# A change to a kernel

A Trainium2 kernel in raw Bass. Each change is traced through the code before it is run; then its result is given, and at the end why.

## The inputs

From the reference program:

~~~python
D_MODEL = 1024
BATCH = 1
SEQ = 512
DEPTH = 1
HGRN_HEADS = 4
HGRN_DK = 128
HGRN_DV = 128
HGRN_WIDTH = HGRN_HEADS * HGRN_DV
HGRN_CHUNK = 64
ATT_HEADS = 8
ATT_DH = 64
ATT_WIDTH = ATT_HEADS * ATT_DH
IDX_HEADS = 8
IDX_DIM = 64
TOPK_MAX = 256
Q_BLOCK = 128
N_BUCKETS = 32
MAX_DISTANCE = 128
MIX_WIDTH = HGRN_WIDTH + ATT_WIDTH
FFN_HIDDEN = -(-8 * D_MODEL // (3 * 256)) * 256
EPS = 1e-6
PROJ_SIZES = (HGRN_HEADS * HGRN_DK,
              HGRN_HEADS * HGRN_DK,
              HGRN_WIDTH,
              HGRN_WIDTH,
              ATT_WIDTH,
              ATT_WIDTH,
              ATT_WIDTH,
              IDX_HEADS * IDX_DIM,
              IDX_DIM,
              IDX_HEADS)
PROJ_TOTAL = sum(PROJ_SIZES)
PROJ_SPLITS = tuple(int(v) for v in np.cumsum(PROJ_SIZES)[:-1])
kernel_name = "hymba_hgrn2_dsa_sandwich_block"
_drawn_inputs = setup_inputs
def setup_inputs(seed: int = 0) -> dict:
    key = jax.random.key(seed)
    ks = jax.random.split(key, 14)
    f32 = jnp.float32
    n = lambda k, shape, s: jax.random.normal(k, shape, f32) * s
    return {
        "x": n(ks[0], (BATCH, SEQ, D_MODEL), 1.0),
        "w_in": n(ks[1], (DEPTH, D_MODEL, PROJ_TOTAL), D_MODEL ** -0.5),
        "lb_logits": n(ks[2], (DEPTH + 1, HGRN_HEADS * HGRN_DK), 0.5),
        "hgrn_gnorm": 1.0 + n(ks[3], (DEPTH, HGRN_DV), 0.1),
        "rel_bias": n(ks[4], (N_BUCKETS, ATT_HEADS), 0.5),
        "w_o": n(ks[5], (DEPTH, MIX_WIDTH, D_MODEL), MIX_WIDTH ** -0.5),
        "norm_pre_mix": 1.0 + n(ks[6], (DEPTH, D_MODEL), 0.1),
        "norm_post_mix": 1.0 + n(ks[7], (DEPTH, D_MODEL), 0.1),
        "norm_pre_ffn": 1.0 + n(ks[8], (DEPTH, D_MODEL), 0.1),
        "norm_post_ffn": 1.0 + n(ks[9], (DEPTH, D_MODEL), 0.1),
        "w_gate": n(ks[10], (DEPTH, D_MODEL, FFN_HIDDEN), D_MODEL ** -0.5),
        "w_up": n(ks[11], (DEPTH, D_MODEL, FFN_HIDDEN), D_MODEL ** -0.5),
        "w_down": n(ks[12], (DEPTH, FFN_HIDDEN, D_MODEL), FFN_HIDDEN ** -0.5),
    }
def setup_inputs(seed=0):
    import zlib
    import numpy as np
    out = dict(_drawn_inputs(seed))
    spreads = {}
    factors = {}
    for name, (base, spread) in spreads.items():
        noise = np.random.default_rng([zlib.crc32(name.encode()), seed]).standard_normal(out[name].shape)
        drawn = base * np.exp(spread * noise) if base else spread * noise
        out[name] = __import__('jax').numpy.asarray(drawn.astype(out[name].dtype))
    for name, factor in factors.items():
        out[name] = (out[name] * factor).astype(out[name].dtype)
    return out
~~~

## The kernel

This version passes the check below. Parts that the changes do not touch are left out, as marked.

~~~python
from contextlib import ExitStack
import numpy as np
import concourse.bass as bass
from concourse import mybir
P = 128
F32 = mybir.dt.float32
F32R = mybir.dt.float32r
U32 = mybir.dt.uint32
ALU = mybir.AluOpType
ACT = mybir.ActivationFunctionType
HEADS_A, DK = 4, 128
HEADS_B, DH = 8, 64
# ... lines 13 to 25 left out
def hymba_layer(nc, x, w_in, lb_logits, hgrn_gnorm, rel_bias, w_o, norm_pre_mix, norm_post_mix,
                norm_pre_ffn, norm_post_ffn, w_gate, w_up, w_down, onehot, out):
    _, S, D = x.shape
    F = w_gate.shape[2]
    TB = S // P
    KT = D // P
    FT = F // P
    W = HEADS_A * DK
    TOP = min(TOPK_MAX, S // 4)
    assert (S, D, W, TB, KT, FT, TOP) == (512, 1024, 512, 4, 8, 22, 128)
# ... lines 36 to 39 left out
    grow = nc.dram_tensor("bias_row", [HEADS_B, S + P], F32, kind="Internal").ap()
    vscr = nc.dram_tensor("odd_v_rows", [TB // 2, P, W], F32, kind="Internal").ap()
    vmir = nc.dram_tensor("odd_v_rows_mirror", [TB // 2, P, W], F32, kind="Internal").ap()
    gscr = nc.dram_tensor("bias_by_distance", [HEADS_B, P, NEAR + P], F32, kind="Internal").ap()
    SEG = {"f": W, "q": 0, "i": 2 * W, "g": 3 * W, "aq": 4 * W, "ak": 5 * W, "av": 6 * W, "iq": 7 * W}
    chunks = [("iq", 0), ("iq", 1), ("ikw", 0)]
    chunks += [(s, c) for s in ("f", "q", "i", "av", "g", "aq", "ak") for c in range(2)]
# ... lines 47 to 49 left out
    for c in range(FT // 2):
        chunks += [("gate", c), ("up", c)]
    J_DN = len(chunks)
    chunks += [("down", c) for c in range(FT // 2)]
    NCH = len(chunks)
    IKW = DH + HEADS_B
# ... lines 56 to 62 left out
    LEVELS = [1, 2, 4, 8, 16, 32, 64]
    G_L0 = first_group["i"] + 1
    LEVEL_AT = {G_L0 + l: l for l in range(len(LEVELS))}
    G_DIAG = G_L0 - 1
    G_ENDS, G_OFF, G_REC, G_YNORM, G_YTURN, G_YGATE = (G_L0 + len(LEVELS) + n for n in (0, 1, 2, 4, 8, 9))
    PAIRS = [(c, s) for c in range(TB) for s in range(c)]
    AHEAD = 3
    G_TOPK = first_group["f"] + 2
# ... lines 71 to 78 stand in the diff
    TURN_BANK = (4, 6, 4, 2)
    with ExitStack() as ctx:
        def sb(name, shape, dt=F32):
            return ctx.enter_context(nc.sbuf_tensor(name, shape, dt))
        def sem(name):
            return ctx.enter_context(nc.semaphore(name))
        PS = ctx.enter_context(nc.psum_tensor("PS", [P, 8, 512], F32))
        hT_hi = sb("hT_hi", [P, KT, S], F32R)
        hT_lo = sb("hT_lo", [P, KT, S], F32R)
        raw = sb("raw", [P, 2, CH])
        w_hi = sb("w_hi", [P, 2, CH], F32R)
        w_lo = sb("w_lo", [P, 2, CH], F32R)
        N1, N2 = FT * 2 * S, 7936
        low = ExitStack()
        A1 = low.enter_context(nc.sbuf_tensor("A1", [P, N1], F32))
        low.close()
        with ExitStack() as low:
            low.enter_context(nc.sbuf_tensor("A1_front", [P, 6144], F32))
            QK = low.enter_context(nc.sbuf_tensor("QK", [P, 3, HEADS_B, S], F32R))
        with ExitStack() as low:
            low.enter_context(nc.sbuf_tensor("A1_most", [P, 18432], F32))
            w_x = low.enter_context(nc.sbuf_tensor("w_x", [P, 2, CH], F32R))
        ff = sb("ff", [P, FT, 2, S], F32R)
        A2 = sb("A2", [P, N2])
        ident = sb("ident", [P, P])
        lmask = sb("lmask", [P, len(LEVELS), 2, 64])
        mirror = sb("mirror", [P, P])
        M0 = sb("M0", [P, P])
        iw = sb("iw", [P, TB, HEADS_B])
        ss = sb("ss", [P, 40])
        ms = sb("ms", [P, 40])
        rstd = sb("rstd", [P, 40])
        mhalf = sb("mhalf", [P, 16])
        lbt = sb("lbt", [P, 2, HEADS_A])
        lbw = sb("lbw", [P, 6, HEADS_A])
        gn = sb("gn", [P, 1])
        eB = sb("eB", [P, HEADS_A, TB])
        top8 = sb("top8", [P, 8])
# ... lines 117 to 123 stand in the diff
        gT, ya, av = a1(0, 2048), a1(2048, 2048), a1(4096, 2048)
        gain_row, ones_row, iwT = A1[0:1, 4096:5120], A1[0:1, 6144:6144 + P], a1(5120, 512)
        V = a1(6144, 2048)
        Z = [a1(8192, 2048), a1(10240, 2048)]
        A = a1(19456, 2048)
        Vn = a1(21504, 1024).rearrange("p (m n) -> p m n", m=2)
        Sd = a1(12288, 2048).rearrange("p (c n) -> p c n", c=TB)
        So = a1(14336, 3072).rearrange("p (i n) -> p i n", i=len(PAIRS))
        UX, LX = a1(17408, 512), a1(17920, 512)
        xin = a1(18432, 4096).rearrange("p (t d) -> p t d", t=TB)
        rl = [a1(18432, 512), a1(18944, 512), a1(3072, 512)]
        DOT_BANK = (4, 5, 7)
# ... lines 136 to 143 stand in the diff
        bT = A2[:, 4096:6144]
        DECAY = {1: bT}
        at = 2048
        for z in LEVELS[1:]:
            DECAY[z] = a1(at, 2048 // z)
            at += 2048 // z
        DECAY[P] = eB[:, :, :].rearrange("p h c -> p (h c)")
        oh_sb, tab, g_sb = A2[0:N_BUCKETS, 4096:4736], A2[0:N_BUCKETS, 4736:4744], A2[0:HEADS_B, 4768:5408]
        gain_mid = A2[:, 4096:6144].rearrange("p (a d) -> p a d", a=2)
        sig = [A2[:, 4096:4608], A2[:, 4608:5120]]
        fraw = [A2[:, 5120:5632], A2[:, 5632:6144]]
# ... lines 155 to 160 stand in the diff
        s_x = [sem(f"x_landed{t}") for t in range(TB)]
        s_gin = sem("gain_in_landed")
        s_ones = sem("row_of_ones")
        s_gps0 = sem("gain_in_psum")
        s_small = sem("small_landed")
        s_raw = [sem(f"raw_landed{i}") for i in range(2)]
        s_ikw = sem("ikw_raw_landed")
        s_hi_half = sem("first_w_hi_half")
# ... lines 169 to 220 left out
        s_yn = sem("hgrn_y_normed")
        s_yt = sem("hgrn_yT_psum")
        s_yg = sem("hgrn_yT_gated")
        s_bm = sem("bias_mask")
        s_qx = sem("query_lo_copied")
        s_qk = sem("logits_psum")
        s_nm = sem("neg_max")
        s_ex = sem("exp_done")
# ... lines 229 to 236 stand in the diff
        s_ylo = sem("attention_yT_lo_ready")
        s_mid = sem("x_and_gains_landed")
        s_wo = sem("mix_out_psum")
        s_x2 = sem("x2_ready")
        s_gu = sem("gate_up_psum")
        s_fs = sem("gate_sigmoid")
        s_fr = sem("ff_raw_ready")
        s_fhi = sem("ff_hi_ready")
# ... lines 245 to 249 left out
        def hb(t, h):
            return t[:, h * S:(h + 1) * S]
        def block_done(i):
            if not 0 <= i - PV_LAG < UNITS:
                return None
            b, h = unit_order[i - PV_LAG]
            return b if h == HEADS_B - 1 and b < TB - 1 else None
        def qk_bank(i):
            return 6 if i % 3 == 2 and i < LAST_KEYS else QK_BANK[i % 3]
        def ended(b):
            return unit_order.index((b, HEADS_B - 1)) + 1
# ... lines 261 to 267 left out
        def evacuated(eng, g):
            eng.wait_ge(s_ev[g % 4], g // 4 + 1)
        NORMS = [("in", t) for t in range(TB)] + [("hgrn", 0)]
        for t in range(TB):
            NORMS += [("mix", t), ("ffn", t)]
        NORMS += [("out", t) for t in range(TB)]
        def norm(kind, t):
            return NORMS.index((kind, t)) + 1
# ... lines 276 to 284 stand in the diff
            elif j < J_FF:
                eng.wait_ge(*((s_wo, TB) if j >= J_FF - 2 else (s_rows, j - J_WO + 1)))
            elif j < J_DN:
                eng.wait_ge(s_gu, 2 * (j - J_FF + 1))
            else:
                eng.wait_ge(s_rows, KT // 2 - 2 + j - J_DN + 1)
        def raw_src(j):
            kind, c = chunks[j]
            if kind == "ikw":
                return wi[:, 8 * W:8 * W + IKW].rearrange("(k p) n -> p k n", p=P)
# ... lines 295 to 297 left out
            if kind in ("i", "av"):
                return wi[c * 4 * P:(c + 1) * 4 * P, SEG[kind]:SEG[kind] + W].rearrange("(k p) n -> p k n", p=P)
# ... lines 300 to 309 left out
        def raw_landed(eng, j):
            if j == J_IKW:
                eng.wait_ge(s_ikw, 16)
            else:
                eng.wait_ge(s_raw[ring_of(j) % 2], 16 * (ring_of(j) // 2 + 1))
        W_SLOT = {J_FF - 1: 2, J_FF: 0, J_FF + 1: 1, J_FF + 2: 2}
        def w_slot(j):
            return W_SLOT.get(j, j % 2)
        def slot_free(eng, j):
            before = [i for i in range(j) if w_slot(i) == w_slot(j)]
# ... lines 320 to 326 stand in the diff
            return view(w_hi[:, w_slot(j), :], j), view(w_lo[:, w_slot(j), :], j)
        def view(t, j):
            kind = chunks[j][0]
            if kind == "ikw":
                return t[:, 0:KT * IKW].rearrange("p (k n) -> p k n", k=KT)
            return t.rearrange("p (k n) -> p k n", k={"wo": 2, "down": 2, "i": KT // 2, "av": KT // 2}.get(kind, KT))
        def upper(t, z, c=None):
            return t.rearrange("p (n u z) -> p n u z", u=2, z=z)
# ... lines 335 to 349 left out
        def _(sp):
# ... lines 351 to 361 left out
            for t in range(TB):
                for half in range(2):
                    c = slice(half * 512, (half + 1) * 512)
# ... lines 365 to 368 left out
        def _(pool):
            n_chain = [0]
            def link(ins):
                n_chain[0] += 1
                ins.then_inc(s_pool, 1)
                pool.wait_ge(s_pool, n_chain[0])
            def inv_of(col):
                pool.tensor_tensor(rstd[:, col:col + 1], ms[:, col:col + 1], mhalf[:, 0:1], ALU.pow).then_inc(s_rs, 1)
            def inv_root(col, n, width):
                link(pool.tensor_scalar(ms[:, col:col + n], ss[:, col:col + n], 1.0 / width, EPS, ALU.mult, ALU.add))
                pool.tensor_tensor(rstd[:, col:col + n], ms[:, col:col + n], mhalf[:, 0:n], ALU.pow).then_inc(s_rs, 1)
            link(pool.memset(ident[:, :], 0.0))
            pool.affine_select(out=ident[:, :], in_=ident[:, :], compare_op=ALU.not_equal, fill=1.0, base=0,
                               pattern=[[-1, P]], channel_multiplier=1).then_inc(s_const, 1)
            pool.memset(ones_row, 1.0).then_inc(s_ones, 1)
            link(pool.memset(mhalf[:, :], -0.5))
# ... lines 385 to 387 left out
            link(pool.memset(lmask[:, :, :, :], 1.0))
            for l, z in enumerate(LEVELS):
                for e, (first, step) in enumerate(((0, 1), (P - 1, -1))):
                    v = lmask[:, l, e, :].rearrange("p (n z) -> p n z", z=z)
                    link(pool.affine_select(out=v, in_=v, compare_op=ALU.is_ge, fill=0.0, base=first,
                                            pattern=[[-2 * z, 64 // z], [0, z]], channel_multiplier=step))
                    link(pool.affine_select(out=v, in_=v, compare_op=ALU.is_ge, fill=0.0, base=z - 1 - first,
                                            pattern=[[2 * z, 64 // z], [0, z]], channel_multiplier=-step))
            link(pool.memset(mirror[:, :], 0.0))
            link(pool.affine_select(out=mirror[:, :], in_=mirror[:, :], compare_op=ALU.not_equal, fill=1.0, base=1 - P,
                                    pattern=[[1, P]], channel_multiplier=1))
            link(pool.memset(M0[:, :], 0.0))
# ... lines 400 to 402 left out
            pool.dma_start(gscr, grow[:, S - NEAR:S + P].unsqueeze(1).to_broadcast([HEADS_B, P, NEAR + P])).then_inc(s_gst, 16)
# ... lines 404 to 411 left out
            for i, z in enumerate(LEVELS):
                halves = DECAY[z].rearrange("p (n u) -> p n u", u=2)
                pool.tensor_tensor(DECAY[2 * z].unsqueeze(2), halves[:, :, 0:1], halves[:, :, 1:2], ALU.mult).then_inc(s_T, 1)
# ... lines 415 to 418 left out
            pool.dma_start(V.rearrange("p (m e n) -> p m e n", e=2, n=W)[:, :, 1, :],
# ... lines 420 to 422 left out
            for h in range(HEADS_B):
                pool.dma_start(Bh[:, h, S - NEAR:S], bass.AP(tensor=gscr.tensor, offset=h * P * (NEAR + P) + P - 1,
                                                             ap=[[NEAR + P - 1, P], [1, NEAR]])).then_inc(s_bh, 16)
            pool.wait_ge(s_far, 16)
            pool.tensor_copy(Bh[:, :, 0:S - NEAR], far[:, :].unsqueeze(2).to_broadcast([P, HEADS_B, S - NEAR])
# ... lines 428 to 435 left out
            pool.tensor_tensor(v, v, rstd[:, 16:32].unsqueeze(2).to_broadcast([P, 16, DK]), ALU.mult).then_inc(s_yn, 1)
            pool.wait_ge(s_yn, 1)
            for h in range(HEADS_B):
                evacuated(pool, first_group["aq"] + h // 2)
                pool.tensor_copy(QX[0:DH, h, :], QS[DH:P, h, :].bitcast(F32)).then_inc(s_qx, 1)
                pool.wait_ge(s_qx, h + 1)
            pool.wait_ge(s_bh, 16 * HEADS_B)
            pool.wait_ge(s_bfar, 1)
            for u in range(UNITS):
                b, h = unit_order[u]
# ... lines 446 to 453 left out
                pool.tensor_tensor(BM[u % 3][:, 0:n], M, Bh[:, h, (TB - 1 - b) * P:S], ALU.subtract).then_inc(s_bm, 1)
            pool.wait_ge(s_bm, UNITS)
# ... lines 456 to 467 left out
        def _(act):
            def split(j):
                raw_landed(act, j)
                slot_free(act, j)
                act.activation(w_split(j)[0], raw_view(j), ACT.Copy).then_inc(s_hi, 1)
            def turn_hi(n, banks, t):
                act.wait_ge(s_hps, n + 1)
                act.activation(hT_hi[:, :, t * P:(t + 1) * P],
                               PS[:, banks:banks + 2, :].rearrange("p a (k t) -> p (a k) t", t=P),
                               ACT.Copy).then_inc(s_hhi, 1)
# ... lines 478 to 483 left out
            def square_in(t):
# ... lines 485 to 489 left out
                act.activation(ms[:, t:t + 1], ss[:, t:t + 1], ACT.Copy, scale=1.0 / D, bias=EPS).then_inc(s_ss, 1)
            def split_first(m):
                raw_landed(act, 0)
                cols = slice(m * P, (m + 1) * P)
                act.activation(w_split(0)[0][:, :, cols], raw_view(0)[:, :, cols], ACT.Copy).then_inc(s_hi if m else s_hi_half, 1)
# ... lines 495 to 499 left out
            act.activation(g_sb[:, 0:S], PS[0:HEADS_B, 0, :], ACT.Copy)
            act.activation(g_sb[:, S:S + P], PS[0:HEADS_B, 1, 0:P], ACT.Copy).then_inc(s_gsb, 1)
# ... lines 502 to 512 left out
            def evac(g, heads=(0, 1)):
# ... lines 514 to 518 left out
                if kind in ("iq", "aq"):
                    if kind == "aq":
                        act.wait_ge(s_o, TB)
                    for e in range(2):
                        scale = -DH ** -0.5 if kind == "aq" else 1.0
                        act.activation(QS[0:DH, 2 * h + e, :], ps[e * DH:(e + 1) * DH, :], ACT.Copy, scale=scale)
                        act.activation(QX[DH:P, 2 * h + e, :], ps[e * DH:(e + 1) * DH, :], ACT.Copy,
                                       scale=scale).then_inc(s_sth, 1)
                elif kind == "ak":
                    for e in heads:
                        act.activation(KS[0:DH, 2 * h + e, :], ps[e * DH:(e + 1) * DH, :], ACT.Copy).then_inc(s_sth, 1)
                elif kind == "ikw":
                    act.wait_ge(s_hx, TB)
                    act.activation(KS[0:DH, 0, :], ps[0:DH, :], ACT.Copy)
                    act.activation(iwT[DH:IKW, :], ps[DH:IKW, :], ACT.Copy).then_inc(s_sth, 2)
# ... lines 534 to 539 left out
                elif kind == "i":
                    if c == 1:
                        even, odd = (first_group["i"] + 2 * m) % 4, (first_group["i"] + 2 * m + 1) % 4
                        act.activation(V[:, 2 * m * W:(2 * m + 1) * W], PS[:, even, :], ACT.Copy).then_inc(s_ev[even], 1)
                        act.activation(Vn[:, m, :], PS[:, odd, :], ACT.Copy).then_inc(s_ev[odd], 1)
# ... lines 545 to 548 left out
                else:
                    for t in (2 * m, 2 * m + 1) if c == 1 else ():
                        b = (first_group["av"] + t) % 4
                        act.activation(av[:, t * W:(t + 1) * W], PS[:, b, :], ACT.Copy).then_inc(s_ev[b], 1)
            def level_operands(l):
                z = LEVELS[l]
                act.wait_ge(s_adv, l + 1)
                if l >= 2:
                    act.wait_ge(s_lvl, TB + 2 * (l - 1))
                act.activation(late(l).rearrange("p (n z) -> p n z", z=z), upper(A, z)[:, :, 1, :], ACT.Copy)
                for e in range(2):
                    o = act.activation(rows_of(early(l), z, e), early_rows(kT, z, e), ACT.Copy)
                o.then_inc(s_Z, 1)
            def y_hi_a(h):
                if h == 0:
# ... lines 564 to 573 stand in the diff
                    n = (b + 1) * P
                    act.wait_ge(s_nm, i + 1)
                    act.activation(Pb[i % 4][:, 0:n], Pb[i % 4][:, 0:n], ACT.Exp, bias=nm[:, i:i + 1], scale=-1.0,
                                   accum_out=sm[:, b * HEADS_B + h:b * HEADS_B + h + 1]).then_inc(s_ex, 1)
                if (i - TURN_LAG) % 2 == 0 and TURN_LAG <= i < UNITS + TURN_LAG:
# ... lines 579 to 584 stand in the diff
            for g, (j, kind, c, m) in enumerate(groups):
                for u in indexer_beside(g):
                    n = (u // 8 + 2) * P
                    act.wait_ge(s_dot, u + 1)
                    if u >= 3:
                        act.wait_ge(s_sc, u - 2)
                    act.activation(rl[u % 3][:, 0:n], PS[:, DOT_BANK[u % 3], 0:n], ACT.Relu).then_inc(s_rl, 1)
                if j + 2 == AHEAD and last_of_chunk(g):
# ... lines 593 to 606 left out
                if g == G_OFF:
                    for i in range(len(PAIRS)):
                        act.wait_ge(s_off, i + 1)
                        act.activation(So[:, i, :], PS[:, 4 + i % 4, :], ACT.Copy).then_inc(s_ofs, 1)
                if g == G_YNORM:
                    act.wait_ge(s_ya, TB)
                    for i in range(16):
                        if i == 8:
                            o.then_inc(s_half, 1)
                            act.wait_ge(s_half, 1)
                        o = act.activation(junk[:, i % 8 * DK:(i % 8 + 1) * DK], ya[:, i * DK:(i + 1) * DK],
                                           ACT.Square, accum_out=ss[:, 16 + i:17 + i])
# ... lines 619 to 624 stand in the diff
            split(J_WO + 3)
            split(J_WO + 4)
            n_squares = [0]
            def mean_square(out, src, col):
                if n_squares[0]:
                    act.wait_ge(s_sqm, n_squares[0])
                act.activation(out, src, ACT.Square, accum_out=ss[:, col:col + 1]).then_inc(s_sqm, 1)
                n_squares[0] += 1
                act.wait_ge(s_sqm, n_squares[0])
                act.activation(ms[:, col:col + 1], ss[:, col:col + 1], ACT.Copy, scale=1.0 / D, bias=EPS).then_inc(s_ss, 1)
# ... lines 635 to 653 left out
            for i in range(FT // 2):
# ... lines 655 to 661 left out
                act.activation(ff[:, 2 * i, 0, :], fraw[0], ACT.Copy).then_inc(s_fhi, 1)
                split(J_FF + 2 * i + 3)
                act.wait_ge(s_fr, 2 * i + 2)
                act.activation(ff[:, 2 * i + 1, 0, :], fraw[1], ACT.Copy).then_inc(s_fhi, 1)
# ... lines 666 to 671 left out
            for half in range(2):
# ... lines 673 to 676 left out
                if half == 0:
                    act.activation(ms[:, 32:33], ss[:, 32:33], ACT.Copy, scale=1.0 / D, bias=EPS).then_inc(s_sqh, 1)
# ... lines 679 to 682 left out
        def _(dve):
            n_chain = [0]
            def link(ins):
                n_chain[0] += 1
                ins.then_inc(s_dve, 1)
                dve.wait_ge(s_dve, n_chain[0])
# ... lines 689 to 692 left out
            def turn_lo(n, banks, t):
                dve.wait_ge(s_hhi, n + 1)
                dve.tensor_tensor(hT_lo[:, :, t * P:(t + 1) * P],
                                  PS[:, banks:banks + 2, :].rearrange("p a (k t) -> p (a k) t", t=P),
                                  hT_hi[:, :, t * P:(t + 1) * P].bitcast(F32), ALU.subtract).then_inc(s_hlo, 1)
            def scale_in(t):
                dve.wait_ge(s_rs, norm("in", t))
                dve.scalar_tensor_tensor(out=xin[:, t, :], in0=xin[:, t, :], scalar=rstd[:, t:t + 1], in1=gain_in,
                                         op0=ALU.mult, op1=ALU.mult).then_inc(s_hx, 1)
            def split_first(m):
# ... lines 703 to 706 left out
                cols = slice(m * P, (m + 1) * P)
# ... lines 708 to 723 left out
            link(dve.tensor_tensor(lbw[:, 0, :], lbt[:, 0, :], lbt[:, 1, :], ALU.max))
# ... lines 725 to 729 left out
            link(dve.tensor_tensor(lbw[:, 3, :], lbw[:, 1, :], lbw[:, 2, :], ALU.add))
            link(dve.reciprocal(lbw[:, 3, :], lbw[:, 3, :]))
            link(dve.tensor_tensor(lbw[:, 4, :], lbw[:, 1, :], lbw[:, 3, :], ALU.mult))
            link(dve.tensor_scalar(lbw[:, 5, :], lbw[:, 4, :], -1.0, 1.0, ALU.mult, ALU.add))
            def silu_mul(g):
# ... lines 735 to 738 left out
                dve.tensor_tensor(dst, PS[:, g % 4, :], dst, ALU.mult).then_inc(s_ev[g % 4], 1)
            def topk_round(r):
# ... lines 741 to 743 left out
                link(dve.max(top8[:, :], SC[b]))
                link(dve.match_replace(SC[b], top8[:, :], SC[b], TAKEN))
                if k == 15:
                    dve.tensor_scalar(SC[b], SC[b], 0.5 * (FUTURE + TAKEN), CLOSED, ALU.is_gt,
                                      ALU.mult).then_inc(s_mask, 1)
# ... lines 749 to 756 left out
            def merge(l):
                z = LEVELS[l]
                dve.wait_ge(s_ma, TB + 2 * l)
                for p in range(TB // 2):
                    dve.wait_ge(s_lvl, TB + 2 * l + p + 1)
                    for e in range(2):
# ... lines 763 to 765 left out
                        m = m.unsqueeze(1).to_broadcast([P, HEADS_A, 64 // z, z])
                        o = dve.copy_predicated(v, m, s)
                    o.then_inc(s_ma, 1)
            def chunk_ends():
# ... lines 770 to 772 left out
                for h in range(HEADS_A):
                    dve.tensor_scalar(UX[:, h * P:(h + 1) * P], hb(A, h)[:, 3 * P:4 * P], eB[:, h, 2:3], None,
                                      ALU.mult)
                    o = dve.tensor_scalar(LX[:, h * P:(h + 1) * P], hb(kT, h)[:, 0:P], eB[:, h, 1:2], None,
                                          ALU.mult)
                o.then_inc(s_end, 1)
            def diagonal():
                dve.wait_ge(s_const, 3)
                for c in range(TB):
                    dve.wait_ge(s_lvl, c + 1)
                    own = (ident, mirror)[c % 2]
                    dve.copy_predicated(Sd[:, c, :].rearrange("p (h t) -> p h t", t=P),
                                        own[:, :].bitcast(U32).unsqueeze(1).to_broadcast([P, HEADS_A, P]),
                                        PS[:, 4 + c, :].rearrange("p (h t) -> p h t", t=P)).then_inc(s_ma, 1)
            def y_gate():
                for h in range(HEADS_A):
                    evacuated(dve, first_group["g"] + h)
                for t in range(TB):
                    dve.wait_ge(s_yt, t + 1)
                    v = gT.rearrange("p (h t) -> p h t", t=S)[:, :, t * P:(t + 1) * P]
                    dve.scalar_tensor_tensor(out=v, in0=PS[:, 4 + t, :].rearrange("p (h t) -> p h t", t=P),
                                             scalar=gn[:, 0:1], in1=v, op0=ALU.mult, op1=ALU.mult).then_inc(s_yg, 1)
            def stack_lo(g, heads=(0, 1)):
# ... lines 796 to 799 left out
                scale = -DH ** -0.5 if kind == "aq" else 1.0
                for e in heads[:1] if kind == "ikw" else heads:
                    dve.wait_ge(s_sth, before + (2 if kind == "ikw" else e + 1))
                    p, i = ps[e * DH:(e + 1) * DH, :], 0 if kind == "ikw" else 2 * h + e
                    if kind in ("iq", "aq"):
                        hi = (QX[DH:P, i, :] if e else QS[0:DH, i, :]).bitcast(F32)
                        outs = (QS[DH:P, i, :], QX[0:DH, i, :])
                    else:
                        hi, outs = KS[0:DH, i, :].bitcast(F32), (KS[DH:P, i, :],)
                    for t in outs[:1] if kind == "aq" else outs:
                        o = dve.scalar_tensor_tensor(out=t, in0=p, scalar=scale, in1=hi, op0=ALU.mult,
# ... lines 811 to 818 left out
            def advance(l):
                if l == 0:
                    for h in range(HEADS_A):
                        evacuated(dve, first_group["q"] + h)
                    dve.tensor_tensor(A, qT, bT, ALU.mult).then_inc(s_adv, 1)
# ... lines 824 to 831 left out
                dve.tensor_tensor(late_half, late_half, half_before.to_broadcast([P, 1024 // z, z]), ALU.mult)
                for e in range(2):
# ... lines 834 to 836 left out
                        blocks = blocks[:, :, ::-1]
                    half_after = blocks.rearrange("p m (n u) -> p m n u", u=2)[:, :, :, 1 - e:2 - e]
                    o = dve.tensor_tensor(early_half, early_half,
                                          half_after.to_broadcast([P, HEADS_A * TB // 2, 64 // z, z]), ALU.mult)
                o.then_inc(s_adv, 1)
            def y_lo_a(h):
                dve.wait_ge(s_yha, h + 1)
# ... lines 844 to 862 stand in the diff
                    dve.wait_ge(s_qk, i + 1)
                    dve.wait_ge(s_bm, i + 1)
                    if i >= 4:
                        dve.wait_ge(s_ptp, i - 3)
                    dve.tensor_tensor_reduce(Pb[i % 4][:, 0:n], PS[:, qk_bank(i), 0:n], BM[i % 3][:, 0:n], 1.0,
                                             3.4e38, ALU.add, ALU.min, nm[:, i:i + 1]).then_inc(s_nm, 1)
                if (i - TURN_LAG) % 2 == 1 and TURN_LAG <= i < UNITS + TURN_LAG:
                    turned_to_sbuf(dve, i - TURN_LAG, dve.tensor_copy)
# ... lines 871 to 876 stand in the diff
                if b is not None:
                    y_lo_b(b)
            for g, (j, kind, _, m) in enumerate(groups):
                if g - 1 == G_DIAG:
                    diagonal()
                elif g - 1 in LEVEL_AT:
                    merge(LEVEL_AT[g - 1])
# ... lines 884 to 889 left out
                for u in indexer_beside(g):
                    b, h = u // 8 + 1, u % 8
                    n = (b + 1) * P
                    if u == 0:
                        dve.wait_ge(s_iwp, 1)
                        dve.tensor_scalar(iw[:, :, :], PS[:, 6, 0:TB * HEADS_B].rearrange("p (t h) -> p t h", t=TB),
                                          HEADS_B ** -0.5 * DH ** -0.5, None, ALU.mult).then_inc(s_iws, 1)
                        dve.wait_ge(s_iws, 1)
                    dve.wait_ge(s_rl, u + 1)
                    if h == 0:
                        o = dve.tensor_scalar(SC[b], rl[u % 3][:, 0:n], iw[:, b, h:h + 1], None, ALU.mult)
                    else:
                        dve.wait_ge(s_sc, u)
                        o = dve.scalar_tensor_tensor(out=SC[b], in0=rl[u % 3][:, 0:n], scalar=iw[:, b, h:h + 1],
                                                     in1=SC[b], op0=ALU.mult, op1=ALU.add)
# ... lines 905 to 919 left out
                if g == first_group["q"] - 1:
                    for h in range(HEADS_A):
                        evacuated(dve, first_group["f"] + h)
                        o = dve.tensor_scalar(hb(bT, h), hb(kT, h), lbw[:, 5, h:h + 1], lbw[:, 4, h:h + 1],
                                              ALU.mult, ALU.add)
                    link(o)
                    for e in range(2):
                        o = dve.tensor_scalar(chunks_of(kT, e), in_row_order(bT, e), -1.0, 1.0, ALU.mult, ALU.add)
                    o.then_inc(s_f, 1)
                if g == G_REC:
                    for c in range(TB):
                        dve.wait_ge(s_o, c + 1)
                        dve.tensor_copy(ya[:, c * W:(c + 1) * W], PS[:, 4 + c, :]).then_inc(s_ya, 1)
                if last_of_chunk(g) and j + 2 <= J_WO and j + 2 != AHEAD:
                    split(j + 2)
                if g >= G_TOPK:
# ... lines 936 to 941 stand in the diff
            split(J_WO + 2)
            split(J_WO + 3)
            split(J_WO + 4)
            dve.wait_ge(s_mid, 16 * 6)
            def add_mix(k):
                dve.wait_ge(s_ss, norm("mix", k))
                link(dve.tensor_tensor(scr[k], PS[:, 2 * k:2 * k + 2, :].rearrange("p a n -> p (a n)"),
                                       gain_mid[:, 0, :], ALU.mult))
                dve.wait_ge(s_rs, norm("mix", k))
                dve.scalar_tensor_tensor(out=x2[:, k, :], in0=scr[k], scalar=rstd[:, 4 + k:5 + k],
                                         in1=x2[:, k, :], op0=ALU.mult, op1=ALU.add).then_inc(s_x2, 1)
            def norm_x2(k):
                dve.wait_ge(s_rs, norm("ffn", k))
                dve.wait_ge(s_x2, k + 1)
                dve.scalar_tensor_tensor(out=scr[k], in0=x2[:, k, :], scalar=rstd[:, 8 + k:9 + k],
                                         in1=gain_mid[:, 1, :], op0=ALU.mult, op1=ALU.mult).then_inc(s_hx, 1)
# ... lines 958 to 970 left out
            def ff_mul(f):
                dve.wait_ge(s_fs, f + 1)
                link(dve.tensor_tensor(sig[f % 2], PS[:, f % 2, :], sig[f % 2], ALU.mult))
# ... lines 974 to 976 left out
                dve.tensor_tensor(fraw[f % 2], PS[:, 2 + f % 2, :], sig[f % 2], ALU.mult).then_inc(s_fr, 1)
# ... lines 978 to 981 left out
            for i in range(FT // 2):
# ... lines 983 to 991 left out
            for t in range(TB):
                o = raw[:, t % 2, D:2 * D]
                if t < TB - 1:
                    dve.wait_ge(s_ss, norm("out", t))
                    link(dve.tensor_tensor(o, PS[:, 2 * t:2 * t + 2, :].rearrange("p a n -> p (a n)"), gain_out,
                                           ALU.mult))
                else:
                    for half in range(2):
                        c = slice(half * 512, (half + 1) * 512)
                        dve.wait_ge(s_sqh, 2 * half + 1)
                        link(dve.tensor_tensor(o[:, c], PS[:, 2 * t + half, :], gain_out[:, c], ALU.mult))
                dve.wait_ge(s_rs, norm("out", t))
                for half in range(2):
                    c = slice(half * 512, (half + 1) * 512)
                    dve.scalar_tensor_tensor(out=x2[:, t, c], in0=o[:, c], scalar=rstd[:, 12 + t:13 + t],
                                             in1=x2[:, t, c], op0=ALU.mult, op1=ALU.add).then_inc(s_fin, 1)
        @block.tensor
        def _(pe):
# ... lines 1010 to 1013 left out
            def feature_group(w, m, M, bank, lo, hi, done, beside=None):
                for k in range(KT):
                    o = passes(k, [x[:, k, m * M:(m + 1) * M] for x in w],
                               [hT[:, k, lo:hi] for hT in (hT_hi, hT_lo)], PS[0:M, bank, lo:hi],
                               k == 0, k == KT - 1)
                    if k == KT - 1 and done is not None:
# ... lines 1020 to 1029 left out
            def project(g):
# ... lines 1031 to 1033 left out
                if kind in ("i", "av"):
                    for t in (2 * m, 2 * m + 1):
# ... lines 1036 to 1038 left out
                        for k in range(KT // 2):
                            o = passes(k, [hT[:, KT // 2 * c + k, t * P:(t + 1) * P] for hT in (hT_hi, hT_lo)],
# ... lines 1041 to 1043 left out
                else:
                    if g >= 4:
                        evacuated(pe, g - 4)
                    feature_group(w, m, IKW if kind == "ikw" else P, g % 4, 0, S, s_proj,
                                  beside(g))
            def turn(src, bank):
                for k in range(KT):
                    o = pe.transpose(PS[:, bank + k // 4, (k % 4) * P:(k % 4 + 1) * P],
                                     src[:, k * P:(k + 1) * P], ident[:, :])
# ... lines 1053 to 1056 left out
            def indexer_dot(g, k):
                u = (g - first_group["f"]) * KT + k - 6
                if u == 0:
                    evacuated(pe, first_group["ikw"])
                    for t in range(TB):
                        o = pe.transpose(PS[:, 6, t * HEADS_B:(t + 1) * HEADS_B], iwT[DH:IKW, t * P:(t + 1) * P],
                                         ident[DH:IKW, DH:IKW])
# ... lines 1064 to 1100 left out
            def recurrence_out():
# ... lines 1102 to 1106 left out
                for c in range(TB):
                    for h in range(HEADS_A):
                        for s in range(c + 1):
                            S_t = Sd[:, c, :] if s == c else So[:, PAIRS.index((c, s)), :]
                            o = pe.matmul(PS[:, 4 + c, h * P:(h + 1) * P], S_t[:, h * P:(h + 1) * P],
                                          V[:, s * W + h * DK:s * W + (h + 1) * DK], start=(s == 0), stop=(s == c))
                    o.then_inc(s_o, 1)
            def turn_y():
                pe.wait_ge(s_yn, 1)
                for t in range(TB):
                    for h in range(HEADS_A):
                        o = pe.transpose(PS[:, 4 + t, h * P:(h + 1) * P],
                                         ya[:, t * W + h * DK:t * W + (h + 1) * DK], ident[:, :])
                    o.then_inc(s_yt, 1)
            def keep_busy(bank, n):
                for _ in range(n):
                    pe.transpose(PS[:, bank, 0:P], ident[:, :], ident[:, :])
# ... lines 1124 to 1135 left out
            pe.matmul(PS[0:HEADS_B, 0, :], tab, oh_sb[:, 0:S], start=True, stop=True)
            pe.matmul(PS[0:HEADS_B, 1, 0:P], tab, oh_sb[:, S:S + P], start=True, stop=True).then_inc(s_gps, 1)
# ... lines 1138 to 1141 left out
            turn_in(2)
            keep_busy(1, 12)
            pe.wait_ge(s_lo_half, 1)
            pe.wait_ge(s_hlo, 2)
            feature_group(w_split(0), 0, P, 0, 0, S // 2, None)
            turn_in(3)
            pe.wait_ge(s_lo, 1)
            feature_group(w_split(0), 1, P, 1, 0, S // 2, None)
# ... lines 1150 to 1162 stand in the diff
                    if i == 0:
                        pe.wait_ge(s_yg, TB)
                    if b == 0:
                        evacuated(pe, first_group["aq"] + h // 2)
                        evacuated(pe, first_group["ak"] + h // 2)
                        pe.wait_ge(s_qx, h + 1)
                    if i == 1:
                        evacuated(pe, len(groups) - 4)
                    elif i == LAST_KEYS:
                        evacuated(pe, len(groups) - 1)
# ... lines 1173 to 1190 stand in the diff
                    if u < 2:
                        evacuated(pe, len(groups) - 3 + u)
                    pe.wait_ge(s_ex, u + 1)
                    if u >= 2:
                        pe.wait_ge(s_pts[u % 2], u // 2)
                    for s in range(unit_order[u][0] + 1):
# ... lines 1197 to 1205 stand in the diff
                    level(LEVEL_AT[g])
                elif g == G_DIAG:
                    diagonals()
                elif g == G_OFF:
                    between_chunks()
                elif g == G_REC:
                    recurrence_out()
                elif g == G_YTURN:
                    turn_y()
            for i in range(9, UNITS + PV_LAG):
# ... lines 1216 to 1225 left out
            pe.wait_ge(s_yla, HEADS_A)
            def y_parts(k):
                return hT_hi[:, k, :], hT_lo[:, k, :]
            for c in range(KT // 2 - 2):
                pe.wait_ge(s_lo, J_WO + c + 1)
                for t in range(TB):
                    if c == 0 and t == 0:
                        pe.wait_ge(s_nm, UNITS)
# ... lines 1234 to 1241 stand in the diff
                o.then_inc(s_rows, 1)
            pe.wait_ge(s_lo, J_FF)
            for t in range(TB):
                for c in (KT // 2 - 2, KT // 2 - 1):
                    if t == 3 and c == KT // 2 - 2:
                        row_block(J_WO + c, 2 * c, y_parts, t, False, False, (0,))
                        pe.wait_ge(s_hx, TB + 2)
                        turn(scr[1], 2)
# ... lines 1250 to 1258 left out
            for m in range(2):
                feature_group(w_split(J_FF), m, P, m, 0, S // 2, None)
# ... lines 1261 to 1263 left out
            for m in range(2):
# ... lines 1265 to 1267 left out
                feature_group(w_split(J_FF + 1), m, P, 2 + m, 0, S // 2, None)
            pe.wait_ge(s_hlo, 2 * TB)
            for j in range(J_FF, J_DN):
                c, up = divmod(j - J_FF, 2)
                pe.wait_ge(s_lo, j + 1)
                for m in range(2):
                    if c >= 1:
                        pe.wait_ge(s_fr, 2 * (c - 1) + m + 1)
                    feature_group(w_split(j), m, P, 2 * up + m, S // 2 if c == 0 else 0, S, s_gu)
            def ff_parts(k):
                return ff[:, k, 0, :], ff[:, k, 1, :]
            C_LAST = FT // 2 - 1
            for c in range(C_LAST - 1):
                pe.wait_ge(s_lo, J_DN + c + 1)
                pe.wait_ge(s_flo, 2 * c + 2)
                for t in (2, 3, 0, 1) if c == 0 else range(TB):
                    if c == 0 and t == 0:
                        pe.wait_ge(s_fr, FT)
                    o = row_block(J_DN + c, 2 * c, ff_parts, t, c == 0, False)
                o.then_inc(s_rows, 1)
            pe.wait_ge(s_flo, FT)
# ... lines 1289 to 1330 left out
~~~

## The check

Each version is built for the chip and then run in the instruction-level simulator with its race detector on. The run must end, and the outputs must be finite and agree with the reference within bounds. A version can fail by a data race, a semaphore race, a deadlock, NaN or inf, wrong values, a read of memory that it has not written, or a refusal by the build. The simulator fills memory that was never written with NaN and refuses most reads of bytes that still belong to an earlier tile.

## Change 1, to the kernel above

~~~diff
--- before.py
+++ after.py
@@ -71,8 +71,8 @@
     UNITS = TB * HEADS_B
     DOTS = (TB - 1) * HEADS_B
     TURN_LAG, PV_LAG = 3, 5
-    unit_order = [(0, h) for h in range(HEADS_B - 2)] + [(1, h) for h in range(5)] + [(0, HEADS_B - 2), (0, HEADS_B - 1)]
-    unit_order += [(1, h) for h in range(5, HEADS_B)] + [(b, h) for b in range(2, TB) for h in range(HEADS_B)]
+    unit_order = [(b, h) for b in (0, 1) for h in range(HEADS_B - 2)]
+    unit_order += [(b, h) for b in (0, 1) for h in (HEADS_B - 2, HEADS_B - 1)] + [(b, h) for b in range(2, TB) for h in range(HEADS_B)]
     LAST_KEYS = unit_order.index((0, HEADS_B - 2))
     BESIDE = {len(groups) - 2: (4, range(4)), len(groups) - 1: (3, range(4, 9))}
     Y_A_AT = {23 + 2 * h: h for h in range(HEADS_A)}
@@ -117,7 +117,6 @@
         far = sb("far", [P, HEADS_B])
         nm = sb("nm", [P, UNITS])
         sm = sb("sm", [P, UNITS])
-        rs = sb("rs", [P, UNITS])
         def a1(o, n):
             return A1[:, o:o + n]
         QS, QX, KS = QK[:, 0], QK[:, 1], QK[:, 2]
@@ -136,8 +135,8 @@
         BM = [a1(18432, 512), a1(18944, 512), a1(3072, 512)]
         QK_BANK = (7, 1, 0)
         Pb = [a1(19456 + 512 * i, 512) for i in range(4)]
-        PT = [a1(21504 + 512 * i, 512) for i in range(2)]
-        yb = [a1(2048, 512), a1(2560, 512)]
+        PT = [a1(21504, 512), a1(22016, 512), a1(2560, 512), a1(3584, 512)]
+        y_sb = a1(2048, 512)
         scr = [a1(6144 + 1024 * i, 1024) for i in range(TB)]
         qT, kT = A2[:, 0:2048], A2[:, 2048:4096]
         x2 = A2[:, 0:4096].rearrange("p (t d) -> p t d", t=TB)
@@ -155,6 +154,7 @@
         SC = {1: A2[:, 6144:6400], 2: A2[:, 6400:6784], 3: A2[:, 6784:7296]}
         gain_out = A2[:, 6144:7168]
         raw_ikw = A2[:, 7296:7296 + KT * IKW]
+        r_wide = A2[:, 7296:7808]
         Bh = A2[:, 0:4096].rearrange("p (h c) -> p h c", h=HEADS_B)
         junk = a1(18432, 1024)
         junk_mid = a1(10240, 1024)
@@ -229,8 +229,10 @@
         s_ptp = sem("probsT_psum")
         s_pts = [sem("probsT_sbuf_even"), sem("probsT_sbuf_odd")]
         s_pv = sem("pv_done")
-        s_yb = sem("attention_y_normed")
-        s_ybt = sem("attention_yT_psum")
+        s_rw = sem("reciprocal_sums_widened")
+        s_rps = sem("reciprocal_sums_psum")
+        s_rsb = sem("reciprocal_sums_sbuf")
+        s_yb = sem("attention_yT_normed")
         s_yha = sem("recurrent_yT_hi_ready")
         s_yla = sem("recurrent_yT_lo_ready")
         s_yhi = sem("attention_yT_hi_ready")
@@ -276,9 +278,9 @@
         def turned_to_sbuf(eng, u, copy):
             n = (unit_order[u][0] + 1) * P
             eng.wait_ge(s_ptp, u + 1)
-            if u >= 2:
-                eng.wait_ge(s_pv, u - 1)
-            copy(PT[u % 2][:, 0:n], PS[:, 2 + u % 2, 0:n]).then_inc(s_pts[u % 2], 1)
+            if u >= 4:
+                eng.wait_ge(s_pv, (u - 4) // 2 + 1)
+            copy(PT[u % 4][:, 0:n], PS[:, 2 + u % 2, 0:n]).then_inc(s_pts[u % 2], 1)
         def used(eng, j):
             if j < J_WO:
                 eng.wait_ge(s_proj, sum(g[0] <= j for g in groups))
@@ -320,7 +322,7 @@
             if before:
                 used(eng, before[-1])
             elif w_slot(j) == 2:
-                eng.wait_ge(s_pv, UNITS)
+                eng.wait_ge(s_pv, UNITS // 2)
         def w_split(j):
             if w_slot(j) == 2:
                 return view(w_x[:, 0, :], j), view(w_x[:, 1, :], j)
@@ -564,10 +566,15 @@
                     act.wait_ge(s_yg, TB)
                     used(act, J_WO - 1)
                 act.activation(hT_hi[:, h, :], hb(gT, h), ACT.Copy).then_inc(s_yha, 1)
+            def take_sums(b):
+                act.wait_ge(s_rps, b + 1)
+                if b:
+                    act.wait_ge(s_ylo, b)
+                act.activation(y_sb, PS[:, 6, :], ACT.Copy).then_inc(s_rsb, 1)
             def y_hi_b(b):
-                act.wait_ge(s_ybt, b + 1)
+                act.wait_ge(s_yb, b + 1)
                 act.activation(hT_hi[:, 4:8, b * P:(b + 1) * P],
-                               PS[:, 6, :].rearrange("p (k t) -> p k t", t=P), ACT.Copy).then_inc(s_yhi, 1)
+                               y_sb.rearrange("p (k t) -> p k t", t=P), ACT.Copy).then_inc(s_yhi, 1)
             def attend(i):
                 if i < UNITS:
                     b, h = unit_order[i]
@@ -579,6 +586,9 @@
                     turned_to_sbuf(act, i - TURN_LAG, lambda o, p: act.activation(o, p, ACT.Copy))
                 if i in Y_A_AT:
                     y_hi_a(Y_A_AT[i])
+                b = block_done(i - 2)
+                if b is not None:
+                    take_sums(b)
                 b = block_done(i - 4)
                 if b is not None:
                     y_hi_b(b)
@@ -619,6 +629,7 @@
                     o.then_inc(s_ss, 1)
             for i in range(9, UNITS + PV_LAG):
                 attend(i)
+            take_sums(TB - 1)
             y_hi_b(TB - 1)
             split(J_WO + 1)
             split(J_WO + 2)
@@ -844,19 +855,18 @@
                 dve.tensor_tensor(hT_lo[:, h, :], hb(gT, h), hT_hi[:, h, :].bitcast(F32), ALU.subtract).then_inc(s_yla, 1)
             def y_lo_b(b):
                 dve.wait_ge(s_yhi, b + 1)
-                dve.tensor_tensor(hT_lo[:, 4:8, b * P:(b + 1) * P],
-                                  PS[:, 6, :].rearrange("p (k t) -> p k t", t=P),
+                dve.tensor_tensor(hT_lo[:, 4:8, b * P:(b + 1) * P], y_sb.rearrange("p (k t) -> p k t", t=P),
                                   hT_hi[:, 4:8, b * P:(b + 1) * P].bitcast(F32), ALU.subtract).then_inc(s_ylo, 1)
+            def widen_sums(b):
+                dve.wait_ge(s_ex, ended(b))
+                if b:
+                    dve.wait_ge(s_rps, b)
+                dve.reciprocal(r_wide.rearrange("p (h d) -> p h d", d=DH),
+                               sm[:, 8 * b:8 * b + 8].unsqueeze(2).to_broadcast([P, HEADS_B, DH])).then_inc(s_rw, 1)
             def y_norm_b(b):
-                u = slice(8 * b, 8 * b + 8)
-                dve.wait_ge(s_ex, ended(b))
-                link(dve.reciprocal(rs[:, u], sm[:, u]))
-                dve.wait_ge(s_pv, ended(b))
-                if b >= 2:
-                    dve.wait_ge(s_ybt, b - 1)
-                dve.tensor_tensor(yb[b % 2].rearrange("p (h d) -> p h d", d=DH),
-                                  PS[:, 4 + b % 2, :].rearrange("p (h d) -> p h d", d=DH),
-                                  rs[:, u].unsqueeze(2).to_broadcast([P, HEADS_B, DH]), ALU.mult).then_inc(s_yb, 1)
+                dve.wait_ge(s_rsb, b + 1)
+                dve.wait_ge(s_pv, ended(b) // 2)
+                dve.tensor_tensor(y_sb, PS[:, 4 + b % 2, :], y_sb, ALU.mult).then_inc(s_yb, 1)
             def attend(i):
                 if i < UNITS:
                     n = (unit_order[i][0] + 1) * P
@@ -871,6 +881,9 @@
                 if i - 2 in Y_A_AT:
                     y_lo_a(Y_A_AT[i - 2])
                 b = block_done(i - 1)
+                if b is not None:
+                    widen_sums(b)
+                b = block_done(i - 3)
                 if b is not None:
                     y_norm_b(b)
                 b = block_done(i - 6)
@@ -936,6 +949,7 @@
                     topk_rounds(topk_share(g)[1])
             for i in range(9, UNITS + PV_LAG):
                 attend(i)
+            widen_sums(TB - 1)
             y_norm_b(TB - 1)
             y_lo_b(TB - 1)
             split(J_WO + 1)
@@ -1150,13 +1164,14 @@
             pe.wait_ge(s_hlo, TB)
             for m in range(2):
                 feature_group(w_split(0), m, P, m, S // 2, S, s_proj)
-            def turn_y_b(b):
-                pe.wait_ge(s_yb, b + 1)
-                if b >= 1:
-                    pe.wait_ge(s_ylo, b)
+            def spread_sums(b):
+                pe.wait_ge(s_rw, b + 1)
+                if b:
+                    pe.wait_ge(s_rsb, b)
                 for k in range(4):
-                    o = pe.transpose(PS[:, 6, k * P:(k + 1) * P], yb[b % 2][:, k * P:(k + 1) * P], ident[:, :])
-                o.then_inc(s_ybt, 1)
+                    o = pe.matmul(PS[:, 6, k * P:(k + 1) * P], r_wide[:, k * P:(k + 1) * P], ident[:, :],
+                                  start=True, stop=True)
+                o.then_inc(s_rps, 1)
             def attend(i):
                 if i < UNITS:
                     b, h = unit_order[i]
@@ -1173,18 +1188,21 @@
                     if i >= 3:
                         pe.wait_ge(s_nm, i - 2)
                     stacked_dots(PS[:, qk_bank(i), 0:(b + 1) * P], b, h, h).then_inc(s_qk, 1)
-                if i >= PV_LAG:
+                if i >= PV_LAG and (i - PV_LAG) % 2:
                     u = i - PV_LAG
-                    b, h = unit_order[u]
-                    pe.wait_ge(s_pts[u % 2], u // 2 + 1)
-                    if u == 0:
+                    b, h = unit_order[u - 1]
+                    for e in range(2):
+                        pe.wait_ge(s_pts[e], u // 2 + 1)
+                    if u == 1:
                         for g in range(first_group["av"], first_group["av"] + 4):
                             evacuated(pe, g)
                     if h == 0 and b >= 2:
                         pe.wait_ge(s_yb, b - 1)
                     for s in range(b + 1):
-                        o = pe.matmul(PS[:, 4 + b % 2, h * DH:(h + 1) * DH], PT[u % 2][:, s * P:(s + 1) * P],
-                                      av[:, s * W + h * DH:s * W + (h + 1) * DH], start=(s == 0), stop=(s == b))
+                        for e in range(2):
+                            o = pe.matmul(PS[e * DH:(e + 1) * DH, 4 + b % 2, h // 2 * P:(h // 2 + 1) * P],
+                                          av[:, s * W + (h + e) * DH:s * W + (h + e + 1) * DH],
+                                          PT[(u - 1 + e) % 4][:, s * P:(s + 1) * P], start=(s == 0), stop=(s == b))
                     o.then_inc(s_pv, 1)
                 if TURN_LAG <= i < UNITS + TURN_LAG:
                     u = i - TURN_LAG
@@ -1197,9 +1215,9 @@
                         o = pe.transpose(PS[:, 2 + u % 2, s * P:(s + 1) * P], Pb[u % 4][:, s * P:(s + 1) * P],
                                          ident[:, :])
                     o.then_inc(s_ptp, 1)
-                b = block_done(i - 3)
+                b = block_done(i - 2)
                 if b is not None:
-                    turn_y_b(b)
+                    spread_sums(b)
             for g in range(2, len(groups)):
                 project(g)
                 if g in LEVEL_AT:
@@ -1234,8 +1252,9 @@
                     elif c == 0 and t == 1:
                         pe.wait_ge(s_pts[0], UNITS // 2)
                         pe.wait_ge(s_pts[1], UNITS // 2)
+                        spread_sums(TB - 1)
                     elif c == 0 and t == 2:
-                        turn_y_b(TB - 1)
+                        pe.wait_ge(s_yb, TB)
                     elif c == 0 and t == 3:
                         pe.wait_ge(s_ylo, TB)
                     o = row_block(J_WO + c, 2 * c, y_parts, t, c == 0, False)
~~~

### Trace

1. Hunks in order.
- `unit_order`: blocks 0 and 1 heads 0-5, then heads 6-7 of each; `LAST_KEYS` goes from 11 to 12, which moves `qk_bank`.
- `rs` removed.
- `PT` grows to four slots (A1 21504, 22016, 2560, 3584); `yb` becomes `y_sb` (A1 2048:2560).
- `r_wide` at A2 7296:7808, over `raw_ikw`.
- New semaphores `s_rw`, `s_rps`, `s_rsb`; `s_ybt` removed.
- `turned_to_sbuf`: slot `u % 4`, waits `s_pv >= (u-4)//2+1`.
- `slot_free`: `s_pv >= 16`.
- ACT: `take_sums` copies bank 6 to `y_sb`; `y_hi_b` reads `y_sb`; calls placed.
- DVE: `widen_sums`, `y_norm_b`, `y_lo_b` on `y_sb`; calls placed.
- PE: `spread_sums` into bank 6; PV in pairs with transposed output in bank 4+b%2; tail calls.

2. Order. Units 0-5 are (0,0..5), 6-11 (1,0..5), 12-13 (0,6),(0,7), 14-15 (1,6),(1,7), 16-23 block 2, 24-31 block 3. Each pair (u-1,u) with u odd shares b and starts at an even h. `ended` = 14, 16, 24, 32, so `ended//2` = 7, 8, 12, 16 pairs. PV runs for u = 1..31 odd (i up to 36), 16 increments, matching `UNITS // 2`. `block_done(x)` fires at x = 18, 20, 28.

3. Schedule per block: widen (DVE) at i = 19, 21, 29; spread (PE) and take (ACT) at 20, 22, 30; norm (DVE) at 21, 23, 31; hi (ACT) at 22, 24, 32; lo (DVE) at 24, 26, 34. The offset 6 of lo is the printed context line `b = block_done(i - 6)`.

4. Can blocks 0 and 1, only two steps apart, close a cycle? ACT at i = 22: `block_done(20)` = 1 gives `take_sums(1)`, and `block_done(18)` = 0 gives `y_hi_b(0)`. The diff puts the `take_sums` call before `b = block_done(i - 4)`. So the ACT stream at i = 22 reads: `take_sums(1)`, then `y_hi_b(0)`.

5. `take_sums(1)` executes `act.wait_ge(s_ylo, b)`, that is `s_ylo >= 1`. The only printed increment of `s_ylo` is in `y_lo_b`; the first is `y_lo_b(0)` on DVE at i = 24, which opens with `dve.wait_ge(s_yhi, b + 1)`, `s_yhi >= 1`. The only printed increment of `s_yhi` is in `y_hi_b`; the first is `y_hi_b(0)` on ACT, which stands behind the wait in step 4. The recurrent half uses separate semaphores, `s_yha` and `s_yla`, so it does not fill these counts. The Trainium skill, page "PSUM — Partial Sum Buffer", states that the ScalarE queue is strict FIFO, so `y_hi_b(0)` cannot pass the wait. ACT waits on `s_ylo` = 0, DVE at i = 24 waits on `s_yhi` = 0: a cycle on every schedule.

6. Does anything stop earlier than i = 22? Block 0 chain: `widen_sums(0)` needs `s_ex >= 14` (ACT i = 13); `spread_sums(0)` needs `s_rw >= 1`; `take_sums(0)` needs `s_rps >= 1`; `y_norm_b(0)` needs `s_rsb >= 1` and `s_pv >= 7` (pair u = 13, PE i = 18). `widen_sums(1)` at 21 needs `s_ex >= 16` and `s_rps >= 1`. `spread_sums(1)` at 22 needs `s_rw >= 2`, `s_rsb >= 1`. All are met, so progress reaches the cycle unless a race is flagged before.

7. PT ring. Copy u happens at i = u+3. u = 4 waits `s_pv >= 1`, pair u = 1 at PE i = 6, which waits `s_pts[0]`, `s_pts[1] >= 1` (copies 0 and 1). Copy 5 waits `s_pv >= 1` too and overwrites slot 1, read by that pair. PE i = 8 (pair 3) needs copies 2 and 3, which have no `s_pv` wait. PE i = 10 (pair 5) needs copies 4 and 5, whose transposes were issued at i = 7 and 8. Copy 31 waits `s_pv >= 14`, the pair holding unit 27. The ring holds.

8. New slots `PT[2]` (2560:3072) and `PT[3]` (3584:4096) lie inside `ya` (2048:4096) and the old DECAY levels; `BM[2]` is 3072:3584, disjoint. Their first writes (copies 2, 3) follow `s_ptp`, hence PE's `pe.wait_ge(s_yg, TB)` at i = 0, which follows the `turn_y` reads of `ya` through `s_yt`. `y_sb`, first written by `take_sums(0)`, follows `s_rps` and the same chain.

9. `r_wide` over `raw_ikw`: 7808 stays below N2 = 7936. The DVE write waits `s_ex >= 14`, long after the split of the ikw chunk, which the ACT and projection chain orders. The rewrite by `widen_sums(1)` waits `s_rps >= 1`, raised on the last spread matmul. `sm` columns 8b..8b+7 are written by the `accum_out` of units up to `ended(b)`.

10. Bank 6. `qk_bank(i)` is 6 for i = 2, 5, 8, 11; i = 11 is new because `LAST_KEYS` = 12. PE waits `s_nm >= i-2` for each logit step, so at i = 11 `s_nm >= 9` frees i = 8's use. At i = 14 bank 0 is first used, after `evacuated(pe, len(groups) - 1)` at i = 12. `spread_sums(0)` at i = 20 follows `s_nm >= 18`, covering unit 11's read. `spread_sums(1)` waits `s_rsb >= 1` for ACT's read of bank 6.

11. PV matmul. Output `PS[e*64:(e+1)*64, 4+b%2, h//2*128:…]`, stationary `av` 128×64, moving `PT` 128×128, all fp32. The two groups e = 0, 1 interleave in one bank but in quadrants 0-1 and 2-3; the same PSUM page states that groups in different quadrants of a bank are independent. A later pair's `start` clears bits of finished columns only, data kept. Output start partition 64 is an allowed column tile. Block 0 in bank 4 is read by `y_norm_b(0)` after `s_pv >= 7`; block 2's first write waits `s_yb >= 1`. First PV now at i = 6, after `s_yg`.

12. Values. `spread_sums` gives `r_wide[:, k*128:…].T`, rows (h%2, d), columns tokens, head pair k; this equals the PV layout and the former transpose layout for `hT_hi[:, 4:8]`. DVE `y_norm_b` has one PSUM input and an in-place `y_sb`, which is legal. `reciprocal` with a broadcast input reads `[P, 8, 64]` into a matching output.

13. Later blocks, briefly: `take_sums(2)` at 30 would need `s_ylo >= 2` (DVE i = 26), and the tail `take_sums(3)` needs `s_ylo >= 3` (i = 34); both orders are sound. Only block 1, placed two steps after block 0, meets the single `y_sb` too early.

14. Weighing. No operand looks refusable, and no unordered access appears before i = 22. The cycle of step 5 (ACT `s_ylo >= 1` ahead of `y_hi_b(0)`, DVE `s_yhi >= 1` ahead of the `s_ylo` increment) is certain on every schedule. A build refusal or an earlier race in lines left out is a small possibility. The forecast is a deadlock at attend step 22.

Verdict before the run: it deadlocks (chance of passing: 2 in 100).

### Result

The version deadlocked.

~~~text
DeadlockException: Deadlock detected!
simulate(): machine quiescent with 24 timeline(s) still parked — deadlock:
  core 0 I-1889: parked on SemWait { wait: SyncWait { sync_type: semaphore, id: 180, ant_name: Some("reciprocal_sums_sbuf"), wait_mode: sem_ge_imm, wait_value: Some(2), wait_reg: None }, receive_overhead_ns: 11 }
  core 0 I-3793: parked on SemWait { wait: SyncWait { sync_type: semaphore, id: 175, ant_name: Some("probsT_sbuf_even"), wait_mode: sem_ge_imm, wait_value: Some(11), wait_reg: None }, receive_overhead_ns: 29 }
  core 0 I-404: parked on SemWait { wait: SyncWait { sync_type: semaphore, id: 172, ant_name: Some("neg_max"), wait_mode: sem_ge_imm, wait_value: Some(25), wait_reg: None }, receive_overhead_ns: 35 }
[cut]
~~~

## Trying a fix

Trace step 5 found it: `take_sums(1)` stands before `y_hi_b(0)`. The printed, cut message adds that DVE parks one step earlier: `reciprocal_sums_sbuf` at 2 is `y_norm_b(1)` at i = 23, before `y_lo_b(0)` at 24. Both streams need block 0 finished first.

~~~diff
--- before.py
+++ after.py
@@ -587,10 +587,10 @@
                 if i in Y_A_AT:
                     y_hi_a(Y_A_AT[i])
+                b = block_done(i - 4)
+                if b is not None:
+                    y_hi_b(b)
                 b = block_done(i - 2)
                 if b is not None:
                     take_sums(b)
-                b = block_done(i - 4)
-                if b is not None:
-                    y_hi_b(b)
             for g, (j, kind, c, m) in enumerate(groups):
                 for u in indexer_beside(g):
@@ -887,5 +887,5 @@
                 if b is not None:
                     y_norm_b(b)
-                b = block_done(i - 6)
+                b = block_done(i - 4)
                 if b is not None:
                     y_lo_b(b)
~~~

At i = 22 ACT runs `y_hi_b(0)`, which needs the norm of DVE step 21, and then `take_sums(1)`. DVE runs `y_lo_b(0)` at 22, ahead of `y_norm_b(1)` at 23, so `s_ylo` reaches 1 without needing the second take. Blocks 2 and 3 keep their order. PE step 22 asks nothing of ACT beyond step 20. The remaining risk is a fault the deadlock hid, in the paired products at partition 64, the tail or left-out lines. Chance of passing: 84 in 100.

The patched version passed the check.

The run confirms that both waits are now met and that they hid no second fault that this check finds; the patched version was not run on a chip. The patch cures the fault: the pair of moves releases `y_sb` before its next use. It gives up slack: DVE asks for `y_hi_b` two steps sooner, and block 1's copy still waits for block 0's low half. Neither hunk was run alone. That PE step 22 needs ACT only up to step 20 rests partly on left-out lines.

## Why change 1 failed

The rule comes from the code: a wait whose increment is issued behind it, on its own engine or behind another wait that depends on it, never passes. The Trainium skill, page "PSUM — Partial Sum Buffer", states that the ScalarE and VectorE queues are strict FIFO. Before the change, `yb` had two slots and `y_norm_b(1)` waited for nothing that block 0 released. A chip would hang too, since the waits cannot be met on any schedule (not run).

The trace in hindsight. The forecast was right. Steps 4 and 5 decided it, but step 5 is false in "DVE at i = 24 waits on `s_yhi` = 0": DVE stops at step 23 and never reaches step 24. That second cycle was missed; by the code, swapping the two ACT calls alone would leave it (not run). Step 9's order between the ikw split and the `r_wide` write rested on left-out lines. The passing run removes step 14's doubt about a refusal or an earlier race, since the patched version keeps the `PT` ring, `r_wide`, bank 6 and the paired matmuls.

To carry over. When a change takes slots from a buffer, or moves stages or consecutive blocks in a hand-staggered pipeline, write out each engine's step number for every stage at the smallest block spacing. Check that the release a reuse wait needs is not issued behind that wait, or behind another wait that depends on it.
